# A change to a kernel

A Trainium2 kernel in raw Bass. Each change is traced through the code before it is run; then its result is given, and at the end why.

## The inputs

From the reference program:

~~~python
D_MODEL = 1024
BATCH = 1
SEQ = 512
DEPTH = 2
GRID_W = 64
CTX_LEN = 256
EPS = 1e-6
A_HEADS = 4
A_QK_DIM = 64
A_V_DIM = 2 * A_QK_DIM
B_HEADS = 8
B_HEAD_DIM = 64
A_Q_W = A_HEADS * 2 * A_QK_DIM
A_V_W = A_HEADS * A_V_DIM
B_W = B_HEADS * B_HEAD_DIM
ATTN_SPLITS = [A_Q_W, 2 * A_Q_W, 2 * A_Q_W + A_V_W, 2 * A_Q_W + A_V_W + B_W, 2 * A_Q_W + A_V_W + 2 * B_W]
ATTN_IN_W = 2 * A_Q_W + A_V_W + 3 * B_W
ATTN_OUT_W = A_V_W + B_W
Q_BLOCK = 128
NA_ROWS = 8
NA_COLS = 16
ROPE_BASE = 10000.0
CHUNK = 128
C_GROUPS = 8
C_WIDTH = D_MODEL
C_GROUP_W = C_WIDTH // C_GROUPS
PEER_HEADS = 8
N_KEYS = 128
N_EXPERTS = N_KEYS * N_KEYS
PEER_KEY_DIM = 256
PEER_HALF = PEER_KEY_DIM // 2
PEER_TOPK = 16
PEER_BLOCK = 128
N_ATTN_LAYERS = (DEPTH + 1) // 2
N_CHUNK_LAYERS = DEPTH // 2
kernel_name = "hybrid_diffattn_natten_chunkgmlp_peer_prefix"
_drawn_inputs = setup_inputs
def setup_inputs(seed: int = 0) -> dict:
    key = jax.random.key(seed)
    ks = jax.random.split(key, 26)
    D = D_MODEL
    La, Lc = N_ATTN_LAYERS, N_CHUNK_LAYERS
    def nrm(k, shape, s):
        return jax.random.normal(k, shape, jnp.float32) * s
    return {
        "x": nrm(ks[0], (BATCH, SEQ, D), 1.0),
        "c": nrm(ks[1], (BATCH, D), 1.0),
        "ctx": nrm(ks[2], (BATCH, CTX_LEN, D), 1.0),
        "c_ctx": nrm(ks[3], (D,), 1.0),
        "w_mod": nrm(ks[4], (DEPTH, D, 6 * D), D ** -0.5),
        "b_mod": nrm(ks[5], (DEPTH, 6 * D), 0.02),
        "attn_w_in": nrm(ks[6], (La, D, ATTN_IN_W), D ** -0.5),
        "attn_w_out": nrm(ks[7], (La, ATTN_OUT_W, D), ATTN_OUT_W ** -0.5),
        "lambda_q1": nrm(ks[8], (La, A_QK_DIM), 0.1),
        "lambda_k1": nrm(ks[9], (La, A_QK_DIM), 0.1),
        "lambda_q2": nrm(ks[10], (La, A_QK_DIM), 0.1),
        "lambda_k2": nrm(ks[11], (La, A_QK_DIM), 0.1),
        "subln_g": 1.0 + nrm(ks[12], (La, A_V_DIM), 0.05),
        "na_rpb": nrm(ks[13], (La, B_HEADS, 2 * NA_ROWS - 1, 2 * NA_COLS - 1), 0.5),
        "chunk_w_in": nrm(ks[14], (Lc, D, 2 * C_WIDTH), D ** -0.5),
        "chunk_b_in": nrm(ks[15], (Lc, 2 * C_WIDTH), 0.02),
        "chunk_ln_g": 1.0 + nrm(ks[16], (Lc, C_WIDTH), 0.05),
        "chunk_ln_b": nrm(ks[17], (Lc, C_WIDTH), 0.02),
        "chunk_w_s": nrm(ks[18], (Lc, C_GROUPS, CHUNK, CHUNK), CHUNK ** -0.5),
        "chunk_b_s": 1.0 + nrm(ks[19], (Lc, C_GROUPS, CHUNK), 0.05),
        "chunk_w_out": nrm(ks[20], (Lc, C_WIDTH, D), C_WIDTH ** -0.5),
        "peer_w_query": nrm(ks[21], (DEPTH, D, PEER_HEADS * PEER_KEY_DIM), D ** -0.5),
        "peer_sub_keys": nrm(ks[22], (DEPTH, PEER_HEADS, 2, N_KEYS, PEER_HALF), PEER_HALF ** -0.5),
        "peer_u": nrm(ks[23], (DEPTH, N_EXPERTS, D), D ** -0.5),
        "peer_v": nrm(ks[24], (DEPTH, N_EXPERTS, D), PEER_HEADS ** -0.5),
        "final_norm_g": 1.0 + nrm(ks[25], (D,), 0.05),
    }
def setup_inputs(seed=0):
    import zlib
    import numpy as np
    out = dict(_drawn_inputs(seed))
    spreads = {}
    factors = {'lambda_k1': 5.891, 'lambda_q2': 6.397, 'chunk_b_in': 3.39, 'chunk_ln_b': 4.607}
    for name, (base, spread) in spreads.items():
        noise = np.random.default_rng([zlib.crc32(name.encode()), seed]).standard_normal(out[name].shape)
        drawn = base * np.exp(spread * noise) if base else spread * noise
        out[name] = jnp.asarray(drawn.astype(out[name].dtype))
    for name, factor in factors.items():
        out[name] = (out[name] * factor).astype(out[name].dtype)
    return out
~~~

## The kernel

This version passes the check below. Parts that the changes do not touch are left out, as marked.

~~~python
import math
from contextlib import ExitStack
import numpy as np
import concourse.bass as bass
from concourse import mybir
F32 = mybir.dt.float32
F32R = mybir.dt.float32r
BF16 = mybir.dt.bfloat16
F16 = mybir.dt.float16
U32 = mybir.dt.uint32
ACT = mybir.ActivationFunctionType
ALU = mybir.AluOpType
AX = mybir.AxisListType.X
P = 128
D = 1024
KT = D // P
T = 512
TT = T // P
TC = 256
TK = T + TC
KK = TK // P
CW = 512
NMOD = 6 * D // CW
GRID_W = 64
NA_ROWS, NA_COLS = 8, 16
HA, HB, DH = 4, 8, 64
QK_SCALE = DH ** -0.5
LAM_INIT = 0.8 - 0.6 * math.exp(-0.3 * 0)
EPS = 1e-6
PH, NKEY, TOPK = 8, 128, 16
HP = 2 * PH
NE = NKEY * NKEY
DEPTH = 2
NEG = -3.0e38
MASKED = -1.0e30
RING = 3
PARTS = 4
# ... lines 38 to 61 left out
GSCALE = float(2 ** 15)
LEAD = 112
GATE_AT = (106, 108, 110)
NPK = PH * TOPK
# ... lines 66 to 71 stand in the diff
def at_least(eng, sem, value):
    if isinstance(value, int) and value <= 0:
        return
    eng.wait_ge(sem, value)
class Chain:
    def __init__(self, eng, sem, start=0):
        self.eng, self.sem, self.n = eng, sem, start
# ... lines 79 to 82 left out
def backbone(nc, a, out):
    with ExitStack() as ctx:
        def sb(name, kib, shape, dt=F32):
            return nc.alloc_sbuf_tensor_at(name, shape, dt, offset=BASE + int(kib * 1024))
        def sem(name):
            return ctx.enter_context(nc.semaphore(name))
        hT = sb("hT", 0, [P, KT, T])
        mods = sb("mods", 16, [P, DEPTH, 6 * KT, 2])
        ones = sb("ones", 16.75, [P, P])
        ident = sb("ident", 17.25, [P, P])
# ... lines 93 to 96 left out
        fing = sb("fing", 19, [P, KT])
# ... lines 98 to 100 left out
        bu = sb("bu", 22, [P, KT])
# ... lines 102 to 107 left out
        ones_row = sb("ones_row", 19.25, [1, P])
# ... lines 109 to 126 left out
        kbT = sb("kbT", 84, [P, HB // 2, TK])
        va = sb("va", 96, [P, KK, CW])
        vb = sb("vb", 108, [P, KK, CW])
        cosT = sb("cosT", 120, [P, T])
        sinT = sb("sinT", 122, [P, T])
        xinhi = sb("xinhi", 166, [P, KT, T], F32R)
        xinlo = sb("xinlo", 24, [P, KT, T], F32R)
        xchi = sb("xchi", 48, [P, KT, TC], F32R)
# ... lines 135 to 150 stand in the diff
        zs = sb("zs", 200.5, [P, 64])
        rz = sb("rz", 200.75, [P, 64])
# ... lines 153 to 224 left out
        Gin = [sb(f"Gin{n}", at, [P, TD]) for n, at in enumerate((186, 204, 96, 97.5))]
# ... lines 226 to 228 left out
        G_dram = [nc.dram_tensor(f"G_scratch{layer}", (NT, P, PD), F32, kind="Internal").ap()
                  for layer in range(DEPTH)]
        GH_dram = [nc.dram_tensor(f"GH_scratch{layer}", (NT, P, P), F32, kind="Internal").ap()
                  for layer in range(DEPTH)]
# ... lines 233 to 242 stand in the diff
        chunks = ([("attn_in", 0, c) for c in range(NIN)] + [("attn_out", 0, c) for c in range(NOUT)]
                  + [("query", 0, c) for c in range(NQ)] + [("gate_in", 0, c) for c in range(NGI)]
                  + [("gate_out", 0, c) for c in range(NOUT)] + [("query", 1, c) for c in range(NQ)])
        W_IN = 0
# ... lines 247 to 253 left out
        slot_of, landed_by, before = [], [], []
        taken = [[] for _ in range(RING + 1)]
        for n, (kind, layer, c) in enumerate(chunks):
# ... lines 257 to 263 left out
        in_evict = []
        IN_BANKS = 6
# ... lines 266 to 269 left out
        def in_job(c, use, bank, operands, shared=None):
# ... lines 271 to 275 left out
        def columns(c, f, x, xl):
            lo = ring_lo[slot_of[W_IN + c]]
# ... lines 278 to 282 left out
        def tokens(c, x, xl, tt):
            lo = ring_lo[slot_of[W_IN + c]]
# ... lines 285 to 289 left out
        for c, (name, dst) in enumerate((("rope", qaT), ("rope", kaT), ("v", va), ("copy", qbT), ("copy", kbT),
                                         ("v", vb))):
            if name == "v":
                for tt in range(KK):
                    x, xl, at = (xinhi, xinlo, tt) if tt < TT else (xchi, xclo, tt - TT)
# ... lines 295 to 312 left out
        ropes = [e[3] for e in in_evict if e[0] == "rope"]
# ... lines 314 to 320 left out
        tab_in = sem("tab_in")
        modall_in = [sem(f"modall_in{c}") for c in range(2 * D // CW)]
# ... lines 323 to 354 left out
        x_scaled = sem("x_scaled")
        x_ready = sem("x_ready")
        proj_mm = sem("proj_mm")
        proj_out = sem("proj_out")
# ... lines 359 to 361 left out
        bias_in = [sem(f"bias_in{n}") for n in range(2)]
        score_mm = sem("score_mm")
# ... lines 364 to 367 left out
        probsT_ready = sem("probsT_ready")
        av_mm = sem("av_mm")
# ... lines 370 to 378 left out
        score_done = sem("score_done")
        S_ready = sem("S_ready")
# ... lines 381 to 387 stand in the diff
        G_zeroed = sem("G_zeroed")
        G_put = [sem(f"G_put{r}") for r in range(TT)]
# ... lines 390 to 447 left out
        units = []
# ... lines 449 to 451 left out
        for h in range(HB // 2):
            for qt in range(TT):
                units.append(("near", h, qt))
        NU = len(units)
        HEAD_END = HA * TT
        K_ORDER = [HA, 0, 1, HA + 1, 2, 3, HA + 2, HA + 3]
        SPLIT_AT = {22: 2, 24: 1, 26: 2, 28: 1, 30: 1}
        MEAN_AT, ROOT_AT, INV_AT = HEAD_END + 1, HEAD_END + 2, HEAD_END + 3
        NORM_AT = {20: 0, 22: 1, 24: 2, 26: 3}
# ... lines 461 to 467 stand in the diff
        NORMS = [(hT, T, xm, 0, sh1, sc1, 0), (ctxT, TC, xc, 0, sh1, sc1, 1), (hT, T, xm, 0, sh2, sc2, 0),
                 (hT, T, xm, 1, sh1, sc1, 0), (hT, T, xm, 1, sh2, sc2, 0), (hT, T, xm, None, None, None, 0)]
        SUMMED = (0, 2, 4, 6)
        POOL_PAIRS = {2: 0, 3: 2, 4: 0, 5: 2}
        def paired(n, j):
            if j < POOL_PAIRS[n]:
                return sq_paired, sum(POOL_PAIRS[w] for w in range(2, n)) + j + 1
# ... lines 475 to 477 left out
        RINV = [rinv, rinvc, rinv, rinv, rinv, rinv]
        NORM_BANK = [6, 6, 0, 2, 0, 2]
        SPLIT_AS = {0: (xinhi, xinlo), 1: (xchi, xclo), 2: (xhi, xlo), 3: (ghi, glo), 4: (xhi, xlo)}
# ... lines 481 to 499 left out
        R_BANK = 6
# ... lines 501 to 515 left out
        def chunk_used(n):
            kind, layer, c = chunks[n]
# ... lines 518 to 528 left out
        def _(sp):
# ... lines 530 to 532 left out
            sp.dma_start(ident[:, :], a["ident"]).then_inc(consts_in, 16)
            def load_chunk(n):
                if before[n] is not None:
                    sp.wait_ge(*chunk_used(before[n]))
                kind, layer, c = chunks[n]
# ... lines 538 to 545 left out
            sp.dma_start(hT[:, :, :], a["xT"].rearrange("(k p) t -> p k t", p=P)).then_inc(h_in, 16)
# ... lines 547 to 551 left out
            def load_mod_part(m):
                if mbefore[m] is not None:
                    sp.wait_ge(mod_read, mbefore[m] - NP1 + 1)
                layer, c, part = m // (PARTS * NMOD), m // PARTS % NMOD, m % PARTS
                rows = KT // PARTS
                sp.dma_start(modw[mslot[m]][:, :, :],
                             a["w_mod"][layer].rearrange("(k p) n -> p k n", p=P)[
                                 :, part * rows:(part + 1) * rows, c * CW:(c + 1) * CW]
                             ).then_inc(mod_in[mslot[m]], 16)
            for m in range(NP1, SOON):
                load_mod_part(m)
# ... lines 563 to 569 stand in the diff
            for _, what, n in sorted(events):
                (load_chunk if what else load_mod_part)(n)
            for n in range(W_OUT, W_OUT + NOUT):
                load_chunk(n)
            def zero_gates(layer, n):
                sp.dma_start(G_dram[layer][n * ZROWS:(n + 1) * ZROWS].rearrange("m p t -> p m t"),
                             zeros[:, :].unsqueeze(1).to_broadcast([P, ZROWS, PD])).then_inc(G_zeroed, 16)
            for h in range(HB // 2):
# ... lines 578 to 586 stand in the diff
                        zero_gates(0, n)
            sp.wait_ge(mix_used, 1)
# ... lines 589 to 684 left out
            for k in range(KT):
                sp.wait_ge(x_scaled, 5 * KT + k + 1)
# ... lines 687 to 689 left out
        def _(act_e):
# ... lines 691 to 705 left out
            def stats(n, while_added=None, while_summed=None):
# ... lines 707 to 709 left out
                for k in range(KT):
# ... lines 711 to 716 left out
                    nc.scalar.activation(squares(n, k), src[:, k, :], ACT.Square).then_inc(sq_ready, 1)
# ... lines 718 to 724 left out
            def shift(n):
                src, width, dst, layer, sh, sc, who = NORMS[n]
                for k in range(KT):
                    act_e.wait_ge(x_scaled, n * KT + k + 1)
                    to = SPLIT_AS[n][0] if n in SPLIT_AS else dst
                    nc.scalar.activation(to[:, k, :], dst[:, k, :], ACT.Identity,
                                         bias=mods[:, layer, sh + k, who:who + 1]).then_inc(x_ready, 1)
            def split_mix(i0, i1):
                for i in range(i0, i1):
# ... lines 734 to 738 left out
                    nc.scalar.copy(mixhi_of(i)[:, :], slots[n][:, mix_row(i), :]).then_inc(mix_hi, 1)
            def row_to_sbuf(n):
                act_e.wait_ge(row_mm, n + 1)
                nc.scalar.copy(modrow[:, n, :], ps[0:2, n, :]).then_inc(row_out, 1)
# ... lines 743 to 752 left out
            def split_in(i):
# ... lines 754 to 758 left out
                nc.scalar.copy(inhi[i % 4][:, :], slots[n][:, i % KT, :]).then_inc(in_hi, 1)
# ... lines 760 to 764 left out
            for i in range(NIN * KT):
                if i % KT == KT - 1:
                    for kind, c, done, dst, bank in in_evict:
                        if c == i // KT:
                            act_e.wait_ge(proj_mm, done)
                            nc.scalar.copy(dst, bank).then_inc(rope_raw if kind == "rope" else proj_out, 1)
# ... lines 771 to 775 left out
            nc.scalar.activation(lamv[:, 2:4], lamv[:, 0:2], ACT.Exp).then_inc(lam_exp, 1)
            def exps(u, m):
                j = 2 * u + m
# ... lines 779 to 792 stand in the diff
                f = h if kind == "diff" else HA + h
                nc.scalar.copy(oT[:, f, qt * P:(qt + 1) * P], o_bank).then_inc(o_out, 1)
                if kind == "diff":
                    at_least(act_e, osum_mm, u - 1)
                    nc.scalar.activation(osq[:, u % 2, :], o_bank, ACT.Square).then_inc(osq_ready, 1)
            done_rows = 0
            def split_rows(n):
                for k in K_ORDER[n:n + 1]:
                    if k < HA:
                        act_e.wait_ge(o_normed, k + 1)
                    else:
                        act_e.wait_ge(o_out, HEAD_END + (k - HA + 1) * TT)
                    nc.scalar.copy(ohi[:, k, :], oT[:, k, :]).then_inc(o_hi, 1)
# ... lines 806 to 821 stand in the diff
                    act_e.wait_ge(oms_ready, 1)
                    nc.scalar.activation(oms[:, 1, :], oms[:, 0, :], ACT.Sqrt).then_inc(orms_ready, 1)
# ... lines 824 to 826 left out
                if u == NU - 3:
                    act_e.wait_ge(av_mm, HEAD_END)
# ... lines 829 to 831 left out
            def split_query(layer, n):
# ... lines 833 to 840 left out
                nc.scalar.copy(qhi_of(layer, n)[:, :, :], ring[slot][:, :, cols]).then_inc(U_hi, 1)
# ... lines 842 to 844 left out
            def peer_route(layer):
# ... lines 846 to 850 left out
                def split_U(m):
                    slot, cols = pair_of(m)
                    act_e.wait_ge(U_in[slot], 16 * sum(w % 3 == slot for w in range(m // 2 + 1))
# ... lines 854 to 858 left out
                    nc.scalar.copy(Uhi[(HP + m) % 3][:, :, :], Uraw[slot][:, :, cols]).then_inc(U_hi, 1)
                queries(layer, NQ1, 6)
                for n in range(HP):
# ... lines 862 to 864 left out
                    nc.scalar.copy(qT[n % 2][:, :], query_bank(n)).then_inc(q_out, 1)
# ... lines 866 to 877 left out
                def gates_out(b):
# ... lines 879 to 881 left out
                    for i in range(2):
# ... lines 883 to 885 left out
                        nc.scalar.activation(G_st[c % 2][:, :, t0:t0 + 4].rearrange("p i t -> p t i"),
                                             hot_bank(half).rearrange("p (t i) -> p t i", t=4), ACT.Copy,
                                             scale=1.0 / GSCALE).then_inc(G_out, 1)
# ... lines 889 to 891 left out
                for m in range(NT):
# ... lines 893 to 897 left out
                    if m in EXP_AT:
                        r = ROUTE[EXP_AT[m]]
                        act_e.wait_ge(gate_logits, layer * TT + EXP_AT[m] + 1)
                        nc.scalar.activation(pick[r][:, 3, :, :], pick[r][:, 3, :, :], ACT.Exp).then_inc(gate_exp, 1)
# ... lines 902 to 908 left out
            def split_V(layer, m):
# ... lines 910 to 912 left out
                nc.scalar.copy(Vhi[m % 3][:, :], Vraw[m % NVRAW][:, :]).then_inc(V_hi, 1)
# ... lines 914 to 923 left out
            def u_out(c):
                for f in range(4 * c, 4 * c + 4):
                    act_e.wait_ge(u_mm, f + 1)
                    nc.scalar.activation(uT[:, f, :], ps[:, f, :], ACT.Gelu_apprx_tanh,
                                         bias=bu[:, f:f + 1]).then_inc(u_gelu, 1)
# ... lines 929 to 947 left out
            for k in range(KT):
                act_e.wait_ge(y_ready, k + 1)
                nc.scalar.copy(yhi[:, k, :], yT[:, k, :]).then_inc(y_hi, 1)
# ... lines 951 to 956 left out
        def _(pe):
# ... lines 958 to 988 left out
            def square_sums(n, j):
                k = SUMMED[j]
                pe.wait_ge(*paired(n, j))
                sums = ps[:, NORM_BANK[n], 0:TT]
# ... lines 993 to 1014 left out
            def rotate(rope):
                pe.wait_ge(rope_raw, rope + 1)
# ... lines 1017 to 1019 left out
            for i in range(NIN * KT):
# ... lines 1021 to 1026 left out
                for job_c, use, bank, operands, shared in in_jobs:
                    if job_c != c:
                        continue
                    if k == 0 and shared != 1 and use >= IN_BANKS:
                        kind, count = bank_user[use - IN_BANKS]
                        pe.wait_ge(rope_raw if kind == "rope" else proj_out, count)
                    if k == 0 and shared == 0:
                        nc.tensor.matmul(ps[:, use % IN_BANKS, :], zero_row[:, :],
                                         zero_row[:, 0:1].to_broadcast([1, T]), start=True, stop=False)
                    for n, (w, x) in enumerate(operands(k)):
                        mm = nc.tensor.matmul(bank, w, x, start=(shared is None and k == 0 and n == 0),
                                              stop=(shared != 0 and k == KT - 1 and n == 2))
                    if k == KT - 1:
                        mm.then_inc(proj_mm, 1)
                if k < KT - 1:
# ... lines 1042 to 1048 stand in the diff
                        modulation(n)
            pe.wait_ge(proj_out, sum(e[0] == "copy" for e in in_evict))
            pe.wait_ge(rope_out, 2 * HA)
            def scores(u):
# ... lines 1053 to 1058 stand in the diff
                        pe.wait_ge(bank_shared, u + 1)
                    mm = nc.tensor.matmul(scores_of(u)[:, m, c0:c1], q[lo:lo + DH, h, qt * P:(qt + 1) * P],
                                          kx[lo:lo + DH, h, c0:c1], start=True, stop=True)
                    if (m, c0) == (1, 0):
                        mm.then_inc(bank_shared, 1)
                mm.then_inc(score_mm, 1)
# ... lines 1065 to 1074 stand in the diff
                pe.wait_ge(probsT_ready, turned_before(u + 1))
                at_least(pe, o_out, u)
                if u == MEAN_AT - 1:
# ... lines 1078 to 1092 stand in the diff
                nc.tensor.matmul(osums[:, u:u + 1], osq[:, u % 2, :], ones[:, 0:1], start=True, stop=True
                                 ).then_inc(osum_mm, 1)
            def spread_roots(u):
                pe.wait_ge(o_out, u - 1)
                pe.wait_ge(spread_ready, NORM_AT[u] + 1)
                nc.tensor.matmul(ps[:, 7, :], ones[:, :], rspread[:, :], start=True, stop=True).then_inc(spread_mm, 1)
# ... lines 1099 to 1116 stand in the diff
            def mix_products(g, ready, count, tile, sem, bias=None, after=None, rounded=None):
                for k in range(KT):
                    pe.wait_ge(mix_split, g * KT + k + 1)
                    if rounded is not None and k < KT - 1:
# ... lines 1121 to 1152 left out
            def tokens_still(hi, lo):
                def tile(g, k, j):
                    rows = slice(j * P, j * P + P)
# ... lines 1156 to 1163 left out
            def peer_route(layer):
# ... lines 1165 to 1172 left out
                def query(n, k, terms=(0, 2, 1)):
                    slot, cols = query_tile(layer, n)
                    hi, lo = qhi_of(layer, n)[:, k, :], ring_lo[slot][:, k, cols]
# ... lines 1176 to 1299 left out
        def _(pool):
# ... lines 1301 to 1323 left out
            def put_gates(layer):
                pool.wait_ge(G_zeroed, 16 * NZERO * (layer + 1))
                for order, h in PUTS:
# ... lines 1327 to 1331 left out
                    for k in range(TOPK):
                        nc.gpsimd.indirect_dma_start(
                            G_dram[layer].rearrange("m p (t o) -> (m p t) o", o=1),
                            bass.IndirectOffsetOnAxis(ap=gidx[r][:, h * TOPK + k:h * TOPK + k + 1], axis=0),
                            pick[r][:, 3, h, k:k + 1], None, compute_op=ALU.add).then_inc(G_put[r], 16)
            def peer_rows(layer):
# ... lines 1338 to 1354 left out
                for p in range(NPK):
                    gather_V(p)
                    if p + TOPK < NPK:
                        gather_act(p + TOPK)
                for k in SUMMED[0:2]:
                    pair(2 * layer + 3, k)
            mix_rest(0, 2 * KT)
            peer_rests(0)
            put_gates(0)
            peer_rows(0)
            mix_rest(2 * KT, 6 * KT + 4)
# ... lines 1366 to 1374 left out
        def _(dve):
            step = Chain(dve, dve_step)
            def modulation(layer, n0, n1, who):
# ... lines 1378 to 1381 left out
                sums = bank[:, col + 2 * n0:col + 2 * n1].rearrange("p (n w) -> p n w", w=2)[:, :, 0:who]
# ... lines 1383 to 1398 left out
            def stats(n):
                width, inv = NORMS[n][1], RINV[n]
# ... lines 1401 to 1413 left out
                nc.vector.reciprocal(inv[:, 0:width], inv[:, 0:width]).then_inc(rinv_ready, 1)
# ... lines 1415 to 1421 left out
            def rest_of_x(n, k, done=xin_split):
                _, _, dst, layer, sh, _, who = NORMS[n]
                hi, lo = SPLIT_AS[n]
# ... lines 1425 to 1429 left out
            def scaled(n):
                src, width, dst, layer, sh, sc, who = NORMS[n]
                if n >= 2:
                    dve.wait_ge(rspread_mm, n - 1)
                    inv = ps[:, R_BANK, :]
                else:
                    dve.wait_ge(rinv_ready, n + 1)
                    inv = RINV[n][:, 0:width]
# ... lines 1438 to 1445 stand in the diff
                    rest_of_x(n, KT - 1, x_split)
            def sum_part(m):
                i, part = m // PARTS, m % PARTS
                if part == 0:
                    at_least(dve, mod_mm, i - 1)
                dve.wait_ge(mod_in[mslot[m]], mlanded[m])
                rows = KT // PARTS
# ... lines 1453 to 1480 left out
            dve.sem_inc(mod_ready, 1)
            for k in range(KT):
                rest_of_x(0, k)
# ... lines 1484 to 1490 stand in the diff
            nc.vector.tensor_scalar(subg8[:, :], sublg[:, :], (1.0 - LAM_INIT) * D, None, ALU.mult
                                    ).then_inc(lam_sum, 1)
            for i in range(NIN * KT):
# ... lines 1494 to 1500 left out
                        sum_part(m)
# ... lines 1502 to 1509 stand in the diff
            dve.wait_ge(rope_out, 2 * HA)
# ... lines 1511 to 1524 stand in the diff
                dve.wait_ge(score_mm, u + 1)
# ... lines 1526 to 1543 stand in the diff
                kind, h, qt = units[u]
                j = 2 * u
                dve.wait_ge(exp_done, j + 2)
                if kind == "diff":
                    step(nc.vector.reciprocal(rz[:, j + 1:j + 2], zs[:, j + 1:j + 2]))
                    step(nc.vector.scalar_tensor_tensor(out=nlr[:, u:u + 1], in0=rz[:, j + 1:j + 2],
                                                        scalar=zs[:, j:j + 1], in1=lamv[:, 5:6],
                                                        op0=ALU.mult, op1=ALU.mult))
                else:
                    step(nc.vector.reciprocal(rz[:, j:j + 2], zs[:, j:j + 2]))
                at_least(dve, probsT_mm, turned_before(u - 1))
                if kind == "diff":
                    to = Abuf[u % 2][:, 0:TK]
                    last = nc.vector.scalar_tensor_tensor(out=to, in0=Ebuf[:, (j + 1) % 4, :], scalar=nlr[:, u:u + 1],
# ... lines 1558 to 1564 stand in the diff
                dve.wait_ge(osum_mm, HEAD_END)
                z0 = zs[:, 0:2 * HEAD_END:2]
                step(nc.vector.scalar_tensor_tensor(out=oms[:, 1, :], in0=z0, scalar=EPS, in1=z0,
                                                    op0=ALU.mult, op1=ALU.mult))
                nc.vector.scalar_tensor_tensor(out=oms[:, 0, :], in0=osums, scalar=float(D // P), in1=oms[:, 1, :],
                                               op0=ALU.mult, op1=ALU.add).then_inc(oms_ready, 1)
# ... lines 1571 to 1575 left out
            def normed(h):
                dve.wait_ge(spread_mm, h + 1)
                nc.vector.scalar_tensor_tensor(out=oT[:, h, :], in0=oT[:, h, :], scalar=subg8[:, :],
                                               in1=ps[:, 7, :], op0=ALU.mult, op1=ALU.mult).then_inc(o_normed, 1)
# ... lines 1580 to 1587 left out
            for u in range(NU):
# ... lines 1589 to 1602 left out
                if u + 2 < NU:
                    maxima(u + 2)
                    ahead = u + 2 + TT - HEAD_END
                    if 0 <= ahead < TT * (HB // 2):
                        masked_bias(ahead // TT, ahead % TT)
            rest_of_rows(KT - 1)
# ... lines 1609 to 1616 stand in the diff
                            join(2 * layer + 2, j)
# ... lines 1618 to 1620 left out
            def peer_route(layer):
# ... lines 1622 to 1626 left out
                def picks(order):
# ... lines 1628 to 1633 left out
                    def top16(rows, vals, ids, src, points):
                        for i in rows:
                            last = nc.vector.max(vals(i)[:, 0:8], src(i))
# ... lines 1637 to 1639 left out
                        for i in rows:
                            last = nc.vector.max_index(ids(i)[:, 0:8], vals(i)[:, 0:8], src(i))
# ... lines 1642 to 1644 left out
                        for i in rows:
                            last = nc.vector.match_replace(src(i), vals(i)[:, 0:8], src(i), NEG)
# ... lines 1647 to 1649 left out
                        for i in rows:
                            last = nc.vector.max(vals(i)[:, 8:16], src(i))
# ... lines 1652 to 1654 left out
                        for i in rows:
                            last = nc.vector.max_index(ids(i)[:, 8:16], vals(i)[:, 8:16], src(i))
# ... lines 1657 to 1662 left out
                    for a0, a1, nb in ((0, FULL, TOPK), (FULL, TOPK, SHORT)):
                        shape = [P, PH, a1 - a0, nb]
                        c0 = 0 if a0 == 0 else FULL * TOPK
                        last = nc.vector.tensor_tensor(
# ... lines 1667 to 1717 left out
                    nc.vector.tensor_scalar(aidx[:, :].rearrange("p (h k) -> p h k", h=PH), key1[:, :, :],
                                            float(T), row_no[:, 0:1], ALU.mult, ALU.add).then_inc(idx_ready, 1)
# ... lines 1720 to 1727 left out
                def turned():
                    dve.wait_ge(pickT_mm, layer + 1)
                    nc.vector.tensor_copy(pickT[:, :, :].rearrange("p n t -> p (n t)"), ps[:, 7, :]
                                          ).then_inc(pickT_out, 1)
# ... lines 1732 to 1897 left out
    mask = np.where((key >= first) & (key < first + NA_COLS), 0.0, MASKED).astype(f)
# ... lines 1899 to 1947 left out
~~~

## The check

Each version is built for the chip and then run in the instruction-level simulator with its race detector on. The run must end, and the outputs must be finite and agree with the reference within bounds. A version can fail by a data race, a semaphore race, a deadlock, NaN or inf, wrong values, a read of memory that it has not written, or a refusal by the build. The simulator fills memory that was never written with NaN and refuses most reads of bytes that still belong to an earlier tile.

## Change 1, to the kernel above

~~~diff
--- before.py
+++ after.py
@@ -66,6 +66,19 @@
 SUM_AT = 8
 NVROW = 4
 NVRAW = 5
+BAND = 16
+SIDE = BAND // 2
+BANDS = ((0, 24), (8, 40), (24, 56), (40, 64))
+NEAR_W = [(c1 - c0) * NA_ROWS for c0, c1 in BANDS]
+TABLES = (0, 1, 1, 2)
+TABLE_BANDS = (0, 1, 3)
+TABLE_AT = [sum(NEAR_W[j] for j in TABLE_BANDS[:n]) for n in range(len(TABLE_BANDS) + 1)]
+MASK_AT = [at // NA_ROWS for at in TABLE_AT]
+TABLE_PARTS = (((0, 0, 24, 0), (1, 8, 32, 0)), ((1, 0, 8, 24), (2, 8, 24, 0), (2, 0, 8, 16)))
+NEAR_KEYS = ([((0, 192),), ((0, 0, P), (128, 0, DH), None)],
+             [((128, 320), (64, 128)), ((0, 0, P), (128, 0, DH), (128, DH, P))],
+             [((256, 448), (192, 256)), ((0, 0, P), (128, 0, DH), (128, DH, P))],
+             [((384, 512), (320, 384)), ((0, 0, P), None, (64, DH, P))])
 FULL, SHORT = 4, 4
 NCAND = FULL * TOPK + (TOPK - FULL) * SHORT
 BASE = 17408
@@ -135,16 +148,17 @@
         xclo = sb("xclo", 40, [P, KT, TC], F32R)
         inhi = [sb(f"inhi{n}", at, [P, CW], F32R) for n, at in enumerate((124, 126, 202, 204))]
         rot = sb("rot", 132, [P, P])
-        mask = sb("mask", 132.5, [P, GRID_W])
+        mask = sb("mask", 132.5, [P, MASK_AT[-1]])
         ropetmp = sb("ropetmp", 198, [P, T])
         oT = sb("oT", 24, [P, KT, T])
-        btab = [sb(f"btab{n}", at, [P, 2, 16, GRID_W]) for n, at in enumerate((40, 174))]
+        btab = [sb(f"btab{n}", at, [P, 2, TABLE_AT[-1]]) for n, at in enumerate((40, 174))]
+        braw = [sb(f"braw{n}", at, [P, 2, TABLE_AT[-1]]) for n, at in enumerate((45, 168.5))]
         osq = sb("osq", 54, [P, 2, P])
         rspread = sb("rspread", 166, [P, T])
         oms = sb("oms", 168, [P, 2, HA * TT])
         Ebuf = sb("Ebuf", 182, [P, 4, TK])
-        ATbuf = [sb(f"ATbuf{n}", at, [P, 2 * TK]) for n, at in enumerate((120, 48))]
-        Abuf = [sb(f"Abuf{n}", at, [P, 2 * TK]) for n, at in enumerate((126, 194))]
+        ATbuf = [sb(f"ATbuf{n}", at, [P, 2 * T]) for n, at in enumerate((120, 50))]
+        Abuf = [sb(f"Abuf{n}", at, [P, 2 * T]) for n, at in enumerate((126, 194))]
         mxc = sb("mxc", 201.25, [P, 2, 2])
         mx = sb("mx", 200, [P, 64])
         nmx = sb("nmx", 200.25, [P, 64])
@@ -233,10 +247,18 @@
         act_dram = [nc.dram_tensor(f"act_scratch{layer}", (NT, P, T), F32, kind="Internal").ap()
                     for layer in range(DEPTH)]
         ps = ctx.enter_context(nc.psum_tensor("ps", [P, 8, T], F32))
+        def near_scores(u, c0, c1):
+            b = 3 * (u % 2)
+            return ps[:, b:b + 2, c0:c1]
+        def by_row(x):
+            return x.rearrange("p (r c) -> p c r", r=NA_ROWS)
+        def by_column(x):
+            return x.rearrange("p (c r) -> p c r", r=NA_ROWS)
         def scores_of(u):
             b = 3 * (u % 2)
             return ps[:, b:b + 3, :].rearrange("p b n -> p (b n)").rearrange("p (m k) -> p m k", m=2)
-        turned = ps[:, 6, :]
+        def turned(u, n):
+            return ps[:, 6 if n == 0 or units[u][0] == "diff" else 5, :]
         o_bank = ps[:, 7, 0:P]
         osums = ps[:, 7, P:P + HA * TT]
         NIN, NOUT, NQ, NGI = 6, 2, 4, 4
@@ -381,7 +403,7 @@
         gate_logits = sem("gate_logits")
         gate_exp = sem("gate_exp")
         pick_ready = sem("pick_ready")
-        bias_used = sem("bias_used")
+        bias_masked = sem("bias_masked")
         bank_shared = sem("bank_shared")
         H_step = sem("H_step")
         zeros_ready = sem("zeros_ready")
@@ -461,7 +483,15 @@
         def maps(u):
             return 1 if units[u][0] == "diff" else 2
         def pieces(u):
-            return ((0, 4), (4, KK)) if maps(u) == 1 else ((0, 4), (4, 8), (8, 2 * KK))
+            return ((0, 4), (4, KK)) if maps(u) == 1 else ((0, 4), (4, 8))
+        def keys_of(u):
+            return (NEAR_W[units[u][2]] if maps(u) == 2 else T) + TC
+        def blocks(u):
+            if maps(u) == 1:
+                return [b * P for b in range(KK)]
+            w, turned_from = NEAR_W[units[u][2]], NEAR_KEYS[units[u][2]][1]
+            side = [part[0] for part in turned_from[1:] if part is not None][0]
+            return [m * T + at for m in range(2) for at in (0, side, w, w + P)]
         def turned_before(u):
             return sum(len(pieces(w)) for w in range(max(u, 0)))
         sh1, sc1, g1, sh2, sc2, g2 = [KT * n for n in range(6)]
@@ -563,7 +593,7 @@
             load_chunk(W_IN + 1)
             for dst, name in ((cosT, "cosT"), (sinT, "sinT"), (rot, "rot"), (lamin, "lam"), (sublg, "subln_g"),
                               (iota, "iota"), (iota16, "iota16"), (iota8, "iota8"),
-                              (fing, "final_g"), (bu, "bu"), (mask, "mask"), (ones_row, "ones_row")):
+                              (fing, "final_g"), (bu, "bu"), (ones_row, "ones_row")):
                 sp.dma_start(dst[tuple(slice(None) for _ in dst.shape)], a[name]).then_inc(tab_in, 16)
             events = [(KT * (c - 1), 1, c) for c in range(2, NIN)]
             events += [(PART_AT[mbefore[m]], 0, m) for m in range(SOON, PARTS * NCH)]
@@ -578,9 +608,22 @@
                 if h < 2:
                     sp.wait_ge(proj_mm, len(in_jobs))
                 else:
-                    sp.wait_ge(bias_used, h - 1)
-                sp.dma_start(btab[h % 2][:, :, :, :], a["btab"][2 * h:2 * h + 2].rearrange("h p s k -> p h s k")
-                             ).then_inc(bias_in[h % 2], 16)
+                    sp.wait_ge(bias_masked, h - 1)
+                if h == 0:
+                    for n, j in enumerate(TABLE_BANDS):
+                        for r in range(NA_ROWS):
+                            sp.dma_start(mask[r:P:NA_ROWS, MASK_AT[n]:MASK_AT[n + 1]],
+                                         a["mask"][j * BAND:(j + 1) * BAND, BANDS[j][0]:BANDS[j][1]]
+                                         ).then_inc(bias_in[0], 16)
+                for r in range(NA_ROWS):
+                    for n, j in enumerate(TABLE_BANDS):
+                        c0, c1 = BANDS[j]
+                        for m in range(2):
+                            sp.dma_start(
+                                braw[h % 2][r:P:NA_ROWS, m, TABLE_AT[n]:TABLE_AT[n + 1]].rearrange(
+                                    "q (s k) -> q s k", s=NA_ROWS),
+                                a["btab"][2 * h + m, j * BAND:(j + 1) * BAND,
+                                          NA_ROWS - 1 - r:2 * NA_ROWS - 1 - r, c0:c1]).then_inc(bias_in[h % 2], 16)
                 if h == 1:
                     sp.wait_ge(zeros_ready, 1)
                     for n in range(NZERO):
@@ -779,14 +822,17 @@
                 if m == 0:
                     act_e.wait_ge(nmax_ready, u + 1)
                     at_least(act_e, probs_ready, u - 1)
-                nc.scalar.activation(Ebuf[:, j % 4, :], scores_of(u)[:, m, :], ACT.Exp, bias=nmx[:, j:j + 1],
+                n = keys_of(u)
+                raw = scores_of(u)[:, m, :] if maps(u) == 1 else near_scores(u, 0, n)[:, m, :]
+                nc.scalar.activation(Ebuf[:, j % 4, 0:n], raw, ACT.Exp, bias=nmx[:, j:j + 1],
                                      scale=QK_SCALE, accum_out=zs[:, j:j + 1]).then_inc(exp_done, 1)
             def probsT_out(u, n):
                 b0, b1 = pieces(u)[n]
                 act_e.wait_ge(probsT_mm, turned_before(u) + n + 1)
                 if n == 0:
                     at_least(act_e, av_mm, u - 1)
-                nc.scalar.copy(ATbuf[u % 2][:, b0 * P:b1 * P], turned[:, 0:(b1 - b0) * P]).then_inc(probsT_ready, 1)
+                nc.scalar.copy(ATbuf[u % 2][:, b0 * P:b1 * P], turned(u, n)[:, 0:(b1 - b0) * P]
+                               ).then_inc(probsT_ready, 1)
             def outputs(u):
                 kind, h, qt = units[u]
                 act_e.wait_ge(av_mm, u + 1)
@@ -806,16 +852,15 @@
             exps(0, 0)
             exps(0, 1)
             for u in range(NU + 1):
-                if u >= 1:
+                if u >= 1 and maps(u - 1) == 1:
                     probsT_out(u - 1, 1)
                 if u + 1 < NU:
                     exps(u + 1, 0)
-                if u >= 1 and maps(u - 1) == 2:
-                    probsT_out(u - 1, 2)
-                if u + 1 < NU:
                     exps(u + 1, 1)
                 if u < NU:
                     probsT_out(u, 0)
+                if u < NU and maps(u) == 2:
+                    probsT_out(u, 1)
                 if u >= 1:
                     outputs(u - 1)
                 if u == ROOT_AT:
@@ -1042,7 +1087,7 @@
                     mm.then_inc(in_used, 1)
                 if i in ROPE_AT:
                     if ROPE_AT[i] == 0:
-                        pe.wait_ge(tab_in, 16 * 12)
+                        pe.wait_ge(tab_in, 16 * 11)
                     rotate(ROPE_AT[i])
                 for n in range(NFIRST, NCH):
                     if MOD_AT[n] == i:
@@ -1053,6 +1098,20 @@
                 kind, h, qt = units[u]
                 at_least(pe, exp_done, 2 * (u - 1))
                 q, kx = (qaT, kaT) if kind == "diff" else (qbT, kbT)
+                if kind == "near":
+                    w = NEAR_W[qt]
+                    parts, c0 = [], 0
+                    for k0, k1 in NEAR_KEYS[qt][0] + ((T, TK),):
+                        parts.append((c0, c0 + k1 - k0, k0, k1))
+                        c0 += k1 - k0
+                    for c0, c1, k0, k1 in parts:
+                        for m in range(2):
+                            lo = DH * m
+                            mm = nc.tensor.matmul(near_scores(u, c0, c1)[:, m, :],
+                                                  q[lo:lo + DH, h, qt * P:(qt + 1) * P], kx[lo:lo + DH, h, k0:k1],
+                                                  start=True, stop=True)
+                    mm.then_inc(score_mm, 1)
+                    return
                 for m, c0, c1 in ((0, 0, T), (1, 0, TC), (1, TC, TK), (0, T, TK)):
                     lo = DH * m
                     if (m, c1) == (0, TK):
@@ -1065,10 +1124,10 @@
             def turn(u, n):
                 b0, b1 = pieces(u)[n]
                 pe.wait_ge(probs_ready, u + 1)
-                at_least(pe, probsT_ready, turned_before(u) + n)
-                for b in range(b0, b1):
-                    mm = nc.tensor.transpose(turned[:, (b - b0) * P:(b - b0 + 1) * P],
-                                             Abuf[u % 2][:, b * P:(b + 1) * P], ident[:, :])
+                at_least(pe, probsT_ready, turned_before(u) + n - (1 if u > HEAD_END else 0))
+                for b, at in enumerate(blocks(u)[b0:b1]):
+                    mm = nc.tensor.transpose(turned(u, n)[:, b * P:(b + 1) * P],
+                                             Abuf[u % 2][:, at:at + P], ident[:, :])
                 mm.then_inc(probsT_mm, 1)
             def av(u):
                 kind, h, qt = units[u]
@@ -1078,15 +1137,27 @@
                     pe.wait_ge(oms_ready, 1)
                 if u + 1 in NORM_AT:
                     pe.wait_ge(o_normed, NORM_AT[u + 1] + 1)
+                if kind == "near":
+                    own, after, ahead = NEAR_KEYS[qt][1]
+                    tiles = [(0, qt, 0, P)]
+                    if after is not None:
+                        tiles.append((1, qt + 1) + after[1:])
+                    tiles.append((2, TT, 0, P))
+                    if ahead is not None:
+                        tiles.append((1, qt - 1) + ahead[1:])
+                    tiles.append((3, TT + 1, 0, P))
+                    for n, tile, p0, p1 in tiles:
+                        for m in range(2):
+                            b = 4 * m + n
+                            mm = nc.tensor.matmul(o_bank[m * DH:(m + 1) * DH, :],
+                                                  vb[p0:p1, tile, (2 * h + m) * DH:(2 * h + m + 1) * DH],
+                                                  ATbuf[u % 2][p0:p1, b * P:(b + 1) * P],
+                                                  start=(n == 0), stop=(n == 3))
+                    mm.then_inc(av_mm, 1)
+                    return
                 for kt in range(KK):
-                    for m in range(maps(u)):
-                        if kind == "diff":
-                            to, v = o_bank, va[:, kt, h * P:(h + 1) * P]
-                        else:
-                            to, v = o_bank[m * DH:(m + 1) * DH, :], vb[:, kt, (2 * h + m) * DH:(2 * h + m + 1) * DH]
-                        b = m * KK + kt
-                        mm = nc.tensor.matmul(to, v, ATbuf[u % 2][:, b * P:(b + 1) * P],
-                                              start=(kt == 0), stop=(kt == KK - 1))
+                    mm = nc.tensor.matmul(o_bank, va[:, kt, h * P:(h + 1) * P], ATbuf[u % 2][:, kt * P:(kt + 1) * P],
+                                          start=(kt == 0), stop=(kt == KK - 1))
                 mm.then_inc(av_mm, 1)
             def square_sum(u):
                 pe.wait_ge(osq_ready, u + 1)
@@ -1099,18 +1170,18 @@
             scores(0)
             scores(1)
             for u in range(NU + 1):
-                if u >= 1:
+                if u >= 1 and maps(u - 1) == 1:
                     turn(u - 1, 1)
                 if u + 2 < NU:
                     scores(u + 2)
-                if u >= 1 and maps(u - 1) == 2:
-                    turn(u - 1, 2)
                 if 2 <= u and u - 2 < HEAD_END:
                     square_sum(u - 2)
                 if u in NORM_AT:
                     spread_roots(u)
                 if u < NU:
                     turn(u, 0)
+                if u < NU and maps(u) == 2:
+                    turn(u, 1)
                 if u >= 1:
                     av(u - 1)
             pe.wait_ge(o_out, NU)
@@ -1438,8 +1509,11 @@
                 split = n >= 2 and n in SPLIT_AS
                 for k in range(KT):
                     scale = fing[:, k:k + 1] if sc is None else mods[:, layer, sc + k, who:who + 1]
-                    nc.vector.scalar_tensor_tensor(out=dst[:, k, :], in0=src[:, k, :], scalar=scale,
-                                                   in1=inv, op0=ALU.mult, op1=ALU.mult).then_inc(x_scaled, 1)
+                    to, rows, roots_of = dst[:, k, :], src[:, k, :], inv
+                    if n == 0:
+                        to, rows, roots_of = by_column(to), by_row(rows), by_row(inv)
+                    nc.vector.scalar_tensor_tensor(out=to, in0=rows, scalar=scale,
+                                                   in1=roots_of, op0=ALU.mult, op1=ALU.mult).then_inc(x_scaled, 1)
                     if split and k >= 1:
                         rest_of_x(n, k - 1, x_split)
                 if split:
@@ -1484,7 +1558,7 @@
                 if k % 2 == 1:
                     sum_part(NP1 + k // 2)
             scaled(1)
-            dve.wait_ge(tab_in, 16 * 12)
+            dve.wait_ge(tab_in, 16 * 11)
             step(nc.vector.tensor_tensor(lamtmp[:, :, :], lamin[:, 0:4:2, :], lamin[:, 1:4:2, :], ALU.mult))
             step(nc.vector.tensor_reduce(lamv[:, 0:2], lamtmp[:, :, :], AX, ALU.add))
             nc.vector.memset(zeros[:, :], 0.0).then_inc(zeros_ready, 1)
@@ -1502,8 +1576,10 @@
                 if i - 1 in ROPE_AT:
                     rope = ROPE_AT[i - 1]
                     dve.wait_ge(rope_mm, rope + 1)
-                    step(nc.vector.tensor_tensor(ropetmp[:, :], ps[:, IN_BANKS, :], sinT[:, :], ALU.mult))
-                    step(nc.vector.tensor_tensor(ropes[rope], ropes[rope], cosT[:, :], ALU.mult))
+                    step(nc.vector.tensor_tensor(by_column(ropetmp[:, :]), by_column(ps[:, IN_BANKS, :]),
+                                                 by_row(sinT[:, :]), ALU.mult))
+                    step(nc.vector.tensor_tensor(by_column(ropes[rope]), by_column(ropes[rope]), by_row(cosT[:, :]),
+                                                 ALU.mult))
                     nc.vector.tensor_tensor(ropes[rope], ropes[rope], ropetmp[:, :], ALU.add).then_inc(rope_out, 1)
             modulation(0, g1, 6 * KT, 1)
             modulation(1, 0, 6 * KT, 1)
@@ -1511,14 +1587,23 @@
             dve.wait_ge(lam_exp, 1)
             step(nc.vector.tensor_tensor(lamv[:, 4:5], lamv[:, 3:4], lamv[:, 2:3], ALU.subtract))
             step(nc.vector.tensor_scalar(lamv[:, 5:6], lamv[:, 4:5], -LAM_INIT, None, ALU.add))
-            step(nc.vector.tensor_scalar(mask[:, :], mask[:, :], 1.0 / QK_SCALE, None, ALU.mult))
             def masked_bias(h, part):
                 if part == 0:
-                    dve.wait_ge(bias_in[h % 2], 16 * (h // 2 + 1))
-                table = btab[h % 2][:, :, :, :].rearrange("p h s k -> p (h s) k")[:, 8 * part:8 * (part + 1), :]
-                step(nc.vector.scalar_tensor_tensor(out=table, in0=table, scalar=1.0 / QK_SCALE,
-                                                    in1=mask[:, :].unsqueeze(1).to_broadcast([P, 8, GRID_W]),
-                                                    op0=ALU.mult, op1=ALU.add))
+                    dve.wait_ge(bias_in[h % 2], 16 * NA_ROWS * len(TABLE_BANDS) * (2 * (h // 2 + 1) + 1 - h % 2))
+                if h == 0 and part == 0:
+                    step(nc.vector.tensor_scalar(mask[:, :], mask[:, :], 1.0 / QK_SCALE, None, ALU.mult))
+                for n, c0, c1, to in TABLE_PARTS[part % 2]:
+                    rows = slice(TABLE_AT[n], TABLE_AT[n + 1])
+                    last = nc.vector.scalar_tensor_tensor(
+                        out=by_column(btab[h % 2][:, part // 2, rows])[:, to:to + c1 - c0, :],
+                        in0=by_row(braw[h % 2][:, part // 2, rows])[:, c0:c1, :], scalar=1.0 / QK_SCALE,
+                        in1=mask[:, MASK_AT[n] + c0:MASK_AT[n] + c1].unsqueeze(2).to_broadcast([P, c1 - c0, NA_ROWS]),
+                        op0=ALU.mult, op1=ALU.add)
+                if part < TT - 1:
+                    step(last)
+                else:
+                    last.then_inc(bias_masked, 1)
+                    dve.wait_ge(bias_masked, h + 1)
             def maxima(u):
                 kind, h, qt = units[u]
                 j = 2 * u
@@ -1526,18 +1611,15 @@
                 if kind == "diff":
                     step(nc.vector.tensor_reduce(mx[:, j:j + 2], scores_of(u), AX, ALU.max))
                 else:
-                    step(nc.vector.tensor_reduce(mxc[:, u % 2, :], scores_of(u)[:, :, T:TK], AX, ALU.max))
-                    row = NA_ROWS - 1 - 2 * qt
+                    w, at = NEAR_W[qt], TABLE_AT[TABLES[qt]]
+                    step(nc.vector.tensor_reduce(mxc[:, u % 2, :], near_scores(u, w, w + TC), AX, ALU.max))
                     for m in range(2):
-                        near = scores_of(u)[:, m, 0:T]
+                        near = near_scores(u, 0, w)[:, m, :]
                         last = nc.vector.tensor_tensor_reduce(
-                            out=near, in0=near,
-                            in1=btab[h % 2][:, m, row:row + NA_ROWS, :].rearrange("p r c -> p (r c)"),
+                            out=near, in0=near, in1=btab[h % 2][:, m, at:at + w],
                             scale=1.0, scalar=mxc[:, u % 2, m:m + 1], op0=ALU.add, op1=ALU.max,
                             accum_out=mx[:, j + m:j + m + 1])
                     step(last)
-                    if qt == TT - 1:
-                        dve.sem_inc(bias_used, 1)
                 nc.vector.tensor_scalar(nmx[:, j:j + 2], mx[:, j:j + 2], -QK_SCALE, None,
                                         ALU.mult).then_inc(nmax_ready, 1)
             def probabilities(u):
@@ -1558,7 +1640,8 @@
                                                           in1=Ebuf[:, j % 4, :], op0=ALU.mult, op1=ALU.add)
                 else:
                     for m in range(2):
-                        last = nc.vector.tensor_scalar(Abuf[u % 2][:, m * TK:(m + 1) * TK], Ebuf[:, (j + m) % 4, :],
+                        n = keys_of(u)
+                        last = nc.vector.tensor_scalar(Abuf[u % 2][:, m * T:m * T + n], Ebuf[:, (j + m) % 4, 0:n],
                                                        rz[:, j + m:j + m + 1], None, ALU.mult)
                 last.then_inc(probs_ready, 1)
             def mean_squares():
@@ -1609,8 +1692,10 @@
             def add_projection(layer):
                 for f in range(KT):
                     dve.wait_ge(h_mm, layer * KT + f + 1)
-                    nc.vector.scalar_tensor_tensor(out=hT[:, f, :], in0=ps[:, f, :],
-                                                   scalar=mods[:, layer, g1 + f, 0:1], in1=hT[:, f, :],
+                    sums, rows = ps[:, f, :], hT[:, f, :]
+                    if layer == 0:
+                        sums, rows = by_column(sums), by_row(rows)
+                    nc.vector.scalar_tensor_tensor(out=rows, in0=sums, scalar=mods[:, layer, g1 + f, 0:1], in1=rows,
                                                    op0=ALU.mult, op1=ALU.add).then_inc(h_added, 1)
                     if f == 3:
                         for j in range(2):
~~~

### Trace

1. Hunks in order.
 - Constants: band, table and key lists.
 - SBUF: `mask` [P,80]; `btab` [P,2,640] at 40/174; new `braw` at 45/168.5; `ATbuf` [P,1024] at 120/50; `Abuf` [P,1024] at 126/194.
 - PSUM: `near_scores` in banks b, b+1; `turned(u, n)` in bank 6 or 5.
 - Semaphore `bias_used` becomes `bias_masked`; `pieces` is redefined, `keys_of` and `blocks` are new.
 - SP: `tab_in` loses one DMA; mask and tables load in strips on `bias_in`.
 - ACT: `exps`, `probsT_out` and loop order. PE: `tab_in` 11, near `scores`, `turn`, `av`, loop order.
 - DVE: permuted `scaled(0)`, rope, `masked_bias`, `maxima`, `probabilities`, `add_projection(0)`.

2. Constants. `NEAR_W` = 192, 256, 256, 192; `TABLE_AT` = 0, 192, 448, 640; `MASK_AT` = 0, 24, 56, 80. A query block is now 16 columns by 8 rows. The clipped 16-wide window for columns 16..31 spans 8..38, inside (8, 40); band 2 has the same offsets shifted by 16, so sharing table 1 holds.

3. SBUF bytes. `btab` is 2·640·4 = 5120 B: 40 to 45 and 174 to 179. `braw`: 45 to 50 and 168.5 to 173.5. `ATbuf[1]` is 4096 B: 50 to 54, where `osq` begins. `oms` ends at 168.125. `Abuf[1]` ends at 198, where `ropetmp` begins. `mask` ends at 132.8125. All printed names are disjoint among the live ones. Neighbours in left-out allocation lines near 132.75 and 169 cannot be tested.

4. Does `braw` land on live data? Both lie over `xclo`/`xchi` or `xinhi`. The DMA follows `sp.wait_ge(proj_mm, len(in_jobs))`, so the projections have finished reading. Loads for h = 2, 3 wait `bias_masked` ≥ 1, 2, raised by the last op of head 0 or 1. The VectorE queue is strict FIFO by the Trainium skill's PSUM page, and the earlier parts also pass `step`. Closed.

5. Semaphore sums. `tab_in`: the list has 11 names after `mask` goes, and both printed waits say 16·11. `bias_in[0]`: 8·3 = 24 mask DMAs plus 8·3·2 = 48 gives 72; the h=0 wait is 24·3 = 72. h=2: 120 against 24·5. `bias_in[1]`: 48 and 96 against 24·2 and 24·4. Every wait takes the full total, so a partial completion cannot meet it.

6. Strip contents. Destination `braw[r:P:8]` steps partitions in dim 0 only, 16 of them, partition 8q+r, matching column-major query order. The source slice `7-r : 15-r` puts key row kr at s = kr-r+7, which is the old convention at first query row: old `row = 7 - 2*qt`. Source rows j·16.. stay below 64. Both sides are [16, 8, width].

7. Table order. For qt=1, `NEAR_KEYS` orders tokens 128..319, then 64..127: columns 16..39, then 8..15, band-relative 8..31 then 0..7. `TABLE_PARTS` writes (1, 8, 32, 0) and (1, 0, 8, 24): same. For qt=3, columns 48..63 then 40..47; parts (2, 8, 24, 0), (2, 0, 8, 16): same. Together the entries cover all 640 columns of each m. The head 0 part 0 mask scaling is stepped before its use.

8. Is `btab` ready in time? `ahead = u - 10`, so head h is masked at u = 10+4h..13+4h; the first `maxima` of the head comes at u = 14+4h. Head 2 overwrites `btab[0]` at u=18, while `maxima(19)`, the last reader of head 0, ran at u=17. Same engine, with `bias_masked` awaited after part 3.

9. Near scores. qt=0 writes columns 0..191 and 192..447; qt=1 writes 0..191, 192..255, 256..511. All fit a bank. m=0 always uses rows 0..63 into bank b, m=1 rows 64..127 into b+1, so the row tiles do not share a bank. `bank_shared` now rises only for units 0..15, whose waits are 1..16 in order. Scores of u wait `exp_done` 2(u-1), which frees the banks of u-2.

10. Could bank 5 collide? Unit 15 uses banks 3..5. `turn(16, 1)` waits `probs_ready` 17, hence exps of unit 16, issued after those of 15 on ACT. Near units never use bank 5 for scores. For u=17: turned_before = 34; `turn(17,0)` waits 33, the bank 6 read of unit 16; `turn(17,1)` waits 34, the bank 5 read. For u=16, the waits are 32 and 33. Each covers the previous reader of its own bank.

11. Blocks and `av`. qt=0: starts 0, 128, 192, 320 in 448 written columns. qt=1: 0, 128, 256, 384 in 512. qt=3: 0, 64, 192, 320. No unwritten column is transposed. qt=1's block 1 holds tokens 256..319 in rows 0..63 (V tile 2, rows 0..63) and 64..127 in rows 64..127 (V tile 0, rows 64..127). qt=3's block at 64 has tokens 320..383 in rows 64..127, used with V tile 2 rows 64..127. qt=2 works likewise. Tokens 448..511 are not counted twice, since `after` is None.

12. Row tiles in bank 7. The PSUM page says that different row tiles writing one bank × quadrant together collide. The rows 0..63 products (`after`) and rows 64..127 products (`ahead`) are separated by full-height n=2 products, which need every row group. Matmuls start and complete in program order, and n=2 overlaps both halves of the array. n=0 carries start for both m, n=3 ends; the bits cleared beside `osums` matter to no open sum.

13. u=0: PE turns piece 0, ACT drains it; u=1: piece 1, then av(0). u=16: PE does turn(15,1), scores(18), square_sum(14), turn(16,0), turn(16,1), av(15); ACT drains 15/1, runs exps(17), drains 16/0 and 16/1, outputs(15). exps(17) needs `maxima(17)` from DVE trip 15. u=32: only av(31), whose pieces were drained in trip 31, and its output. Does a cycle form? None on printed lines.

14. Token order. `scaled(0)` writes `by_column(dst)` from `by_row` of source and roots, so token c·8+r receives r·64+c. Rope views bank and data by column, tables by row, and the final add is flat over equally ordered buffers. Differential attention is unchanged by a common key permutation. `add_projection(0)` adds `by_column(sums)` into `by_row` of `hT`, restoring row order; later norms stay flat. VectorE takes at most one PSUM input in each of these, and the steps are within partitions.

15. Weighing. The riskiest new accesses are the half-height `av` products in bank 7, closed by the full products between them, and bank 5 reuse, closed by the shifted `probsT_ready` waits. What remains is unseen neighbours in SBUF. The forecast is that the version passes.

Verdict before the run: it passes the check (chance of passing: 84 in 100).

### Result

The version failed with a data race.

~~~text
PsumBankConflict: PSUM bank conflict (core 0): PE WRITE(ps) and the earlier PE WRITE(ps) both use PSUM bank 7, partitions 0-31, and nothing orders them: the earlier instruction is PE instruction #1339 and engine PE is only synchronized with PE instructions through #1324. PSUM collision: two Tensor Engine matmuls from different row tiles (stationary operands at SBUF partitions 0 and 64, tiling mode 64x64) write the same PSUM bank quadrant (partitions 0-63 and 0-63) without ordering. The PE array runs different row tiles of one tiling mode concurrently; on trn2 this is NRT error 1004 (PSUM_COLLISION) at 4 or more fp32 columns per matmul and silently wrong sums at 1-2 columns.
Prior Instruction I-8879 :  PE Matmult out=[dt.float32@ps_set+3584:[[4096, 64], [1, 128]]] in=[dt.float32@ATbuf1_133_set+128:[[1024, 64], [1, 128]], dt.float32@vb_109_set+1024:[[3072, 64], [1, 64]]] start_tensor_calc=False stop_tensor_calc=False tile_size=(64, 64) tile_position=(0, 0) 
Current Instruction I-8883 :  PE Matmult out=[dt.float32@ps_set+3584:[[4096, 64], [1, 128]]] in=[dt.float32@ATbuf1_133_set+65664:[[1024, 64], [1, 128]], dt.float32@vb_109_set+196608:[[3072, 64], [1, 64]]] start_tensor_calc=False stop_tensor_calc=False tile_size=(64, 64) tile_position=(64, 0) 
~~~

## Trying a fix

The message names two PE writes of bank 7: I-8879 at tile position (0, 0), reading `ATbuf1` column 128 and V tile 2, and I-8883 at (64, 0), reading partitions 64..127 and V tile 0. They are the m=0 `after` and `ahead` products of `av(17)`, where qt=1; qt=2 has the same pair. The added `for n, tile, p0, p1 in tiles:` issues both without a wait. The message counts no order from the two full-height n=2 products between them, and PE is synchronized only through #1324. The repair here makes `ahead` wait for the completed `after` products. `bank_shared` already orders row tiles and stops at 16, so pairs raise it to `HEAD_END + 2 * h + qt`. Near `scores` keep row tiles in separate banks, and `o_out` separates units.

~~~diff
--- before.py
+++ after.py
@@ -1148,4 +1148,6 @@
                     tiles.append((3, TT + 1, 0, P))
                     for n, tile, p0, p1 in tiles:
+                        if (len(tiles), p0) == (5, DH):
+                            pe.wait_ge(bank_shared, HEAD_END + 2 * h + qt)
                         for m in range(2):
                             b = 4 * m + n
@@ -1154,4 +1156,6 @@
                                                   ATbuf[u % 2][p0:p1, b * P:(b + 1) * P],
                                                   start=(n == 0), stop=(n == 3))
+                        if (len(tiles), p1) == (5, DH):
+                            mm.then_inc(bank_shared, 1)
                     mm.then_inc(av_mm, 1)
                     return
~~~

The m=1 `after` product raises `bank_shared` on completion, and PE finishes the m=0 product before it, so the wait orders both before either `ahead` product. The counts run 17, 18 for head 0 up to 23, 24 for head 3, after every differential wait, so none is met early and none lacks its increment. The risks are a left-out reader of `bank_shared`, unlikely since the change already lowered its total, and a later fault in values or SBUF neighbours that the race hid. Chance of passing: 82 in 100.

The patched version passed the check.

The pass confirms that the one missing order was between the `after` and `ahead` products; the patched version was not run on a chip. The patch cures the fault: at qt=1 and qt=2 the `ahead` products wait for both `after` products. It keeps the rest of the change. That no left-out line reads `bank_shared` was the forecast's guess.

## Why change 1 failed

The rule comes from the message and the Trainium skill's PSUM page: different row tiles of one tiling mode may not write one bank × quadrant at the same time, and software must order them. Before the change each product of `av` read its V tile over all 128 partitions, so bank 7 had no second row tile. Chip harm is unclear: the page reports measured collisions of such tiles, and no run shown here puts this order, with full-height products between them, on a chip.

The trace in hindsight. Step 12 went wrong. It named this place and the right rule, then closed it with "are separated by full-height n=2 products, which need every row group". It took an intervening product and program order as the ordering that the PSUM page leaves to software synchronisation. In the failing version `mm.then_inc(av_mm, 1)` comes only after the whole loop over `tiles`. The patched version puts an increment and a wait inside that loop. Step 15 repeats the error by calling the access closed.

The recounted semaphore sums of steps 5 and 10 hold.

To carry over. When a change cuts one contraction into products whose operands start at different SBUF partitions, list the row tile, the tiling mode, the PSUM bank and the quadrants written of each and look for a wait or an explicit drain between different row tiles of one tiling mode that write the same bank × quadrant. Do not count a full-height matmul between them as that order.
